# A change to a kernel

A Trainium2 kernel in raw Bass. Each change is traced through the code before it is run; then its result is given, and at the end why.

## The inputs

From the reference program:

~~~python
D_MODEL = 1024
BATCH = 1
SEQ = 256
DEPTH = 1
N_META = 16
D_SSD = D_MODEL
D_CONF = D_MODEL
D_MIX = D_SSD + D_CONF
SSD_HEADDIM = 64
SSD_HEADS = D_SSD // SSD_HEADDIM
SSD_GROUPS = 4
SSD_HPG = SSD_HEADS // SSD_GROUPS
SSD_STATE = 128
SSD_CONV = 4
SSD_CHUNK = 128
D_XBC = D_SSD + 2 * SSD_GROUPS * SSD_STATE
CONF_KERNEL = 31
D_IN = D_SSD + D_XBC + SSD_HEADS + 2 * D_CONF
PEER_HEADS = 8
PEER_NKEYS = 128
PEER_EXPERTS = PEER_NKEYS * PEER_NKEYS
PEER_DKEY = 256
PEER_TOPK = 16
PEER_BLOCK = 256
EPS = 1e-5
DEPTH_2 = 2
CHUNK = 64
Q_BLOCK = 128
N_MIXERS = 3
NEG_INF = -1e30
REL_BUCKETS = 32
REL_MAX_DIST = 128
REL_HEADS = 16
D_FF = 2816
A_HEADS = 8
A_HD = 64
A_VD = 2 * A_HD
B_HEADS = 16
B_Q_RANK = 256
B_KV_RANK = 256
B_VD = 64
IDX_HEADS = 8
IDX_DIM = 64
TOPK_MAX = 256
C_Q_HEADS = 16
C_KV_HEADS = 2
C_GROUP = C_Q_HEADS // C_KV_HEADS
C_HD = 64
WINDOW = 128
WINDOW_CHUNKS = -(-WINDOW // CHUNK)
C_BEHIND = WINDOW_CHUNKS * CHUNK
_drawn_inputs = setup_inputs
def setup_inputs(seed=0):
    out = dict(first_inputs(seed))
    for name, value in second_inputs(seed + 1).items():
        if name != "x":
            out[name + "_2"] = value
    return out
def setup_inputs(seed=0):
    import zlib
    import numpy as np
    out = dict(_drawn_inputs(seed))
    spreads = {}
    factors = {'ssd_D': 2.938, 'conf_ln_b': 2.92, 'b_q_norm_2': 8.0}
    for name, (base, spread) in spreads.items():
        noise = np.random.default_rng([zlib.crc32(name.encode()), seed]).standard_normal(out[name].shape)
        drawn = base * np.exp(spread * noise) if base else spread * noise
        out[name] = __import__('jax').numpy.asarray(drawn.astype(out[name].dtype))
    for name, factor in factors.items():
        out[name] = (out[name] * factor).astype(out[name].dtype)
    return out
~~~

## The kernel

This version passes the check below. Parts that the changes do not touch are left out, as marked.

~~~python
from contextlib import ExitStack
import numpy as np
import concourse.bass as bass
from concourse import mybir
F32 = mybir.dt.float32
F32R = mybir.dt.float32r
BF16 = mybir.dt.bfloat16
U32 = mybir.dt.uint32
ALU = mybir.AluOpType
ACT = mybir.ActivationFunctionType
AX = mybir.AxisListType.X
P = 128
D = 1024
KD = D // P
SEQ = 256
META = 16
T = META + SEQ
RING = 4
FF_CHUNKS = 2816 // P
SLOT = KD * P
PARTS = 2
# ... lines 22 to 37 left out
BUCKETS = 32
GATED_AT = HEADS * TILE_W + 4 * T + TILE_W + 3 * REL + HEADS * P + HEADS
PHASES = [
    ("conf", 16, 8, 16, 4), ("xbc", 16, 8, 16, 4), ("z", 8, 8, 8, 4),
    ("mix_out", 16, 8, 8, 2), ("query", 16, 8, 16, 4),
    ("down", 128, 8, 128, 4), ("up", 128, 8, 0, 4),
    ("ffn1_in", 44, 8, 44, 4), ("ffn1_out", 24, 8, 8, 4),
# ... lines 45 to 51 left out
UNIT0, OUT0, UNITS, SPLIT0 = {}, {}, {}, {}
_u = _o = _v = 0
for _name, _units, _m, _outs, _nb in PHASES:
    UNIT0[_name], OUT0[_name], UNITS[_name], SPLIT0[_name] = _u, _o, _units, _v
# ... lines 56 to 68 left out
CON = {}
_c = 0
for _name, _n in [("ident", P), ("mean_d", P), ("ones", P), ("mean_256", P), ("mean_64", P),
# ... lines 72 to 75 left out
def shape_constants():
    i = np.arange(P)
    con = np.zeros((P, N_CON), np.float32)
    put = lambda name, m: con.__setitem__((slice(None), slice(CON[name], CON[name] + m.shape[1])), m)
    put("ident", np.eye(P))
    put("mean_d", np.full((P, P), 1 / D))
# ... lines 82 to 90 left out
    chunk = np.concatenate([np.zeros(META), 1 + np.arange(SEQ) // 64])
# ... lines 92 to 96 left out
    half, exact = BUCKETS // 2, BUCKETS // 4
    large = exact + (np.log(np.maximum(n, 1).astype(np.float32) / np.float32(exact))
                     / np.float32(np.log(128 / exact)) * np.float32(half - exact)).astype(np.int32)
    bucket = np.where(rel > 0, half, 0) + np.where(n < exact, n, np.minimum(large, half - 1))
    onehot = (np.arange(BUCKETS)[:, None] == bucket[None, :]).astype(np.float32)
    return con, mask, onehot
def build(nc, a, out):
    h_spill = nc.dram_tensor("h_spill", (P, KD, SEQ), F32, kind="Internal").ap()
    bias_rows = nc.dram_tensor("bias_rows", (HEADS, P * REL), F32, kind="Internal").ap()
    with ExitStack() as ctx:
        def sb(name, shape, dt=F32):
            return ctx.enter_context(nc.sbuf_tensor(name, shape, dt))
        def sem(name):
            return ctx.enter_context(nc.semaphore(name))
        with nc.sbuf_tensor("router", [P, KD * T], F32) as router:
            pass
        h = sb("h", [P, KD, T])
        with nc.sbuf_tensor("diff", [P, 2, 4, P], F32) as diff:
# ... lines 115 to 117 left out
        with nc.sbuf_tensor("hots", [P, KD * T], F32) as hots:
            pass
        with nc.sbuf_tensor("hid_parts", [P, 4, SEQ], F32R) as hid_parts:
# ... lines 121 to 124 left out
        with nc.sbuf_tensor("ring_lo", [P, RING, SLOT], F32R) as ring_lo:
            pass
        ring = sb("ring", [P, RING, SLOT])
        w_hi = sb("w_hi", [P, RING, SLOT], F32R)
# ... lines 129 to 133 left out
        ps = ctx.enter_context(nc.psum_tensor("ps", [P, 8, 512], F32))
        ident = con[:, CON["ident"]:CON["ident"] + P]
# ... lines 136 to 153 left out
        def bc(v, axis, n):
            shape = list(v.shape)
            shape.insert(axis, n)
            return v.unsqueeze(axis).broadcast_to(shape)
# ... lines 158 to 163 left out
        unit_done = sem("unit_done")
        acc_free = sem("acc_free")
        h_ready = sem("h_ready")
        hw_ready, sq_ready = sem("hw_ready"), sem("sq_ready")
# ... lines 168 to 185 left out
        with nc.sbuf_tensor("before", [P, GATED_AT], F32):
            with nc.sbuf_tensor("gated_hi", [P, FF_CHUNKS, T], F32R) as gated_hi:
                with nc.sbuf_tensor("gated_lo", [P, FF_CHUNKS, T], F32R) as gated_lo:
                    pass
        big = sb("big", [P, P * SEQ])
        m1 = Carve(big, P * SEQ)
        glu = m1(KD, CONF_TAPS - 1 + T)
        pair_at = m1.at
        pair_a, pair_g = m1(2, T), m1(2, T)
        state_at = m1.at
        raw = m1(4, SSD_TAPS - 1 + T)
        conv = m1(4, T)
        xbc = m1(16, T)
        z = m1(KD, SEQ)
        mix = m1(16, SEQ)
        y = mix[:, 0:KD, :]
        conf = mix[:, KD:2 * KD, :]
        hw_mix = m1(KD, T)
        w_dt = m1(KD, HEADS)
        dt_rows = m1(12, T)
        dt_tok = m1(3, 2 * HEADS)
        cum = m1(3, 3 * HEADS)
        dta_rows = m1(2, HEADS * P)
        xdt = m1(3, D)
        b_tok = m1(2, GROUPS * P)
        ecs, dec_l = m1(2, 512), m1(2, 512)
        m1.at = state_at
        state = m1(2, D)
        m1.at = pair_at
        cs_c = m1(2, 512)
        m1.at = pair_at
        gate_std = m1(GROUPS, SEQ)
        gate_rstd = gate_std
# ... lines 219 to 224 stand in the diff
        SAFE = m2.at // SEQ // RING
        scores = m2(2, HEADS, KEYS)
        rt = Carve(router, KD * T)
        top_v, top_f = rt(2, TOPK), rt(2, TOPK)
        cand = rt(TOPK, TOPK)
        pick_a, pick_b = rt(TOPK, TOPK), rt(TOPK, TOPK)
        pos_f = rt(2, TOPK)
        exp_1, exp_2, gate = rt(2, P), rt(2, P), rt(2, P)
        gsum = rt(2, PEER_HEADS)
        ht = Carve(hots, KD * T)
        hot_b, hot_a = ht(8, P), ht(8, P)
        zeros = ht(1, P)[:, 0, :]
        m3 = Carve(big, P * SEQ)
        bias = m3(HEADS, TILE_W)
        up_a, up_b = m3(2, T), m3(2, T)
        mask = m3(1, TILE_W)
        top = m3.at
        u_rows = m3(2, REL)
        onehot = m3(1, REL)
        bias_cols = m3(HEADS, P)
        rel_w = m3(1, HEADS)
        m3.at = top
        q_a, k_a, v_a = m3(KD, T), m3(KD, T), m3(KD, T)
        v_tok = m3(3, D)
        soft = m3(4, TILE_W + META)
        p_t0, p_t1 = m3(2, T), m3(2, SEQ + P)
        o_a = m3(KD, T)
        small = m3(1, 80)
        m3.at = top
        lat = m3(4, T)
        k_idx = m3(1, T)
        w_idx = m3(1, SEQ)
        w_tok = m3(2, 8)
        q_idx = m3(4, SEQ)
        q_abs = m3(2 * HEADS, SEQ)
        soft_b = m3(2, TILE_W)
        pb_0, pb_1 = m3(2, SEQ), m3(2, SEQ + P)
        relu = m3(2, TILE_W)
        sel = m3(1, TILE_W)
        top8 = m3(1, 16)
        small_b = m3(1, 64)
        g_b = m3(1, 2)
        v_b = m3(3, D)
        o_b = m3(KD, SEQ)
        sel_bf = sb("sel_bf", [P, TILE_W], BF16)
        wdt_loaded, pads_clear = sem("wdt_loaded"), sem("pads_clear")
        dt_mm, dt_abs, dt_exp, dt_u, dt_log, dt_done, dt_turned, dt_copied = [
            sem(n) for n in ("dt_mm", "dt_abs", "dt_exp", "dt_u", "dt_log", "dt_done", "dt_turned", "dt_copied")]
        sig_ready = sem("sig_ready")
        xconv_ready, xbc_ready, z_ready = sem("xconv_ready"), sem("xbc_ready"), sem("z_ready")
        cum_mm, cum_exp = sem("cum_mm"), sem("cum_exp")
        dta_spread = sem("dta_spread")
        turned, xdt_done, btok_done, xdtd_done = sem("turned"), sem("xdt_done"), sem("btok_done"), sem("xdtd_done")
        state_mm, state_done = sem("state_mm"), sem("state_done")
        x_mm, ecs_done, dec_in, dec_done, m_done, cs_done, y_mm, y_done = [
            sem(n) for n in ("x_mm", "ecs_done", "dec_in", "dec_done", "m_done", "cs_done", "y_mm", "y_done")]
        gated_y, gsq_done, gstat, gstd_done = sem("gated_y"), sem("gsq_done"), sem("gstat"), sem("gstd_done")
        mean_mm, centred, csq_done, var_mm, cstd_done, ln_in, mix_ready = [
            sem(n) for n in ("mean_mm", "centred", "csq_done", "var_mm", "cstd_done", "ln_in", "mix_ready")]
        conf_done = sem("conf_done")
        keys_loaded, s_mm, s_done, xn_ready = [
# ... lines 286 to 291 stand in the diff
        meta_loaded = sem("meta_loaded")
        rel_loaded, cols_ready, u_mm, u_copied, bias_loaded, bias_ready = [
            sem(n) for n in ("rel_loaded", "cols_ready", "u_mm", "u_copied", "bias_loaded", "bias_ready")]
        silu_ready, gated_ready = sem("silu_ready"), sem("gated_ready")
        qk_sq, qk_stat, qk_std, qk_ready, v_turned, v_copied = [
            sem(n) for n in ("qk_sq", "qk_stat", "qk_std", "qk_ready", "v_turned", "v_copied")]
        lam_in, lam_mm, lam_exp = sem("lam_in"), sem("lam_mm"), sem("lam_exp")
        logits_mm, soft_in, soft_exp, p_ready, p_turned, p_copied, o_mm, o_copied = [
            sem(n) for n in ("logits_mm", "soft_in", "soft_exp", "p_ready", "p_turned", "p_copied", "o_mm", "o_copied")]
        o_sq, o_stat, o_std, o_ready = sem("o_sq"), sem("o_stat"), sem("o_std"), sem("o_ready")
        lat_sq, lat_stat, lat_std, lat_done = [
            sem(n) for n in ("lat_sq", "lat_stat", "lat_std", "lat_done")]
        w_turned, idx_mm, relu_done, sel_ready = [
            sem(n) for n in ("w_turned", "idx_mm", "relu_done", "sel_ready")]
        qa_sq, qa_stat, qa_std, qa_ready = [
            sem(n) for n in ("qa_sq", "qa_stat", "qa_std", "qa_ready")]
        b_logits, b_soft_in, b_exp, b_p_ready, b_turned, b_copied, b_o_mm, b_o_ready = [
            sem(n) for n in ("b_logits", "b_soft_in", "b_exp", "b_p_ready", "b_turned", "b_copied", "b_o_mm", "b_o_ready")]
        part_mm, score_step = sem("part_mm"), sem("score_step")
        hi_done = sem("hi_done")
        split_done = sem("split_done")
        hid_hi_done, hid_split, h_spilled, h_back, xn_raw, gated_raw, gated_hi_done, hwf_ready = [
            sem(n) for n in ("hid_hi_done", "hid_split", "h_spilled", "h_back", "xn_raw", "gated_raw", "gated_hi_done", "hwf_ready")]
        u_stored = [sem("u_stored_0"), sem("u_stored_1")]
        def hid_sq(k):
            return glu[:, k, 0:SEQ]
        block = ctx.enter_context(nc.Block())
        def part_high(eng, name, it, c):
            u = UNIT0[name] + c
            eng.wait_ge(slot_loaded[u % RING], (it + (u // RING + 1)) * 16)
            nc.scalar.activation(w_hi[:, u % RING, :], ring[:, u % RING, :], ACT.Copy).then_inc(hi_done, 1)
        def part_low(eng, name, it, c):
            u, v = UNIT0[name] + c, SPLIT0[name] + c
            eng.wait_ge(hi_done, it * 4 + (v + 1))
            eng.tensor_tensor(ring_lo[:, u % RING, :], ring[:, u % RING, :], w_hi[:, u % RING, :].bitcast(F32),
                              ALU.subtract).then_inc(split_done, 1)
# ... lines 328 to 333 left out
        def _(sp):
            def load_unit(name, i, s):
                w = a[name]
                m, c = w.shape[2], w.shape[3]
                src = w[i] if isinstance(i, int) else w[bass.ds(i, 1)].rearrange("a p k c -> (a p) k c")
                sp.dma_start(ring[:, s, 0:m * c], src.rearrange("p k c -> p (k c)")).then_inc(slot_loaded[s], 16)
            def stream(name, first=0, last=None):
                u0, n = UNIT0[name], UNITS[name]
                with sp.Fori(first, last or n // RING) as it:
                    for s in range(RING):
                        sp.wait_ge(unit_done, it * RING + (u0 + s - RING + 1))
                        load_unit(name, it * RING + s, s)
            sp.dma_start(h[:, :, META:T], a["x"]).then_inc(h_loaded, 16)
            sp.dma_start(h[:, :, 0:META], a["meta"]).then_inc(h_loaded, 16)
            sp.dma_start(vec[:, :], a["vec"]).then_inc(vec_loaded, 16)
            sp.dma_start(con[:, :], a["con"]).then_inc(con_loaded, 16)
            sp.dma_start(w_heads[:, :, :].rearrange("p k c -> p (k c)"), a["w_heads"]).then_inc(con_loaded, 16)
            sp.dma_start(w_dt.rearrange("p k c -> p (k c)"), a["w_dt"]).then_inc(wdt_loaded, 16)
            for s in range(RING):
                load_unit("conf", s, s)
            stream("conf", 1)
            for name in ("xbc", "z", "mix_out"):
                stream(name)
            sp.wait_ge(hw_ready, 8 * NORM["peer"] + 8)
            sp.dma_start(keys_t.rearrange("p k c -> p (k c)"), a["keys"]).then_inc(keys_loaded, 16)
            sp.wait_ge(acc_free, OUT0["mix_out"] + KD)
            sp.dma_start(h_spill, h[:, :, META:T]).then_inc(h_spilled, 16)
            stream("query")
            stream("down")
            stream("up", 0, 1)
            sp.wait_ge(route_turned, 1)
            sp.wait_ge(h_spilled, 16)
# ... lines 366 to 376 stand in the diff
            for i, (part, n) in enumerate([(p, k) for p, n in (("b_lat", 4), ("b_idx", 1), ("b_uq", 9), ("b_uv", 2))
                                           for k in range(n)]):
                u = UNIT0["b_in"] + i
                sp.wait_ge(unit_done, u - RING + 1)
                load_unit(part, n, u % RING)
            for name in ("b_out", "ffn4_in", "ffn4_out"):
                stream(name)
            sp.wait_ge(acc_free, OUT0["ffn4_out"] + KD)
            sp.dma_start(out, h[:, :, META:T]).then_inc(stored, 16)
            sp.wait_ge(stored, 16)
        @block.tensor
        def _(pe):
            def acc_bank(b, n):
                return ps[:, b, 0:n]
            def whole(u_it, s, bank_out, rhs, k0=0, start=True, stop=True):
                pe.wait_ge(slot_loaded[s], u_it * 16)
                for k in range(KD):
                    last = nc.tensor.matmul(bank_out, ring[:, s, k * P:(k + 1) * P], rhs(k0 + k),
                                            start=start and k == 0, stop=stop and k == KD - 1)
                last.then_inc(unit_done, 1)
            def split(units, b, bank_out, hi, lo, m=KD, k0=0, start=True, stop=True):
                pe.wait_ge(split_done, units)
                for k in range(m):
                    w = slice(k * P, (k + 1) * P)
                    nc.tensor.matmul(bank_out, w_hi[:, b, w], hi(k0 + k), start=start and k == 0, stop=False)
                    nc.tensor.matmul(bank_out, w_hi[:, b, w], lo(k0 + k), start=False, stop=False)
                    last = nc.tensor.matmul(bank_out, ring_lo[:, b, w], hi(k0 + k), start=False, stop=stop and k == m - 1)
                last.then_inc(unit_done, 1)
            def normed(c0, c1=T):
                return lambda k: hw_hi[:, k, c0:c1], lambda k: hw_lo[:, k, c0:c1]
# ... lines 407 to 416 left out
            def straight(name, i, parts, n, banks=4):
                bank_wait(name, i, banks)
                u = UNIT0[name] + i
                split(SPLIT0[name] + i + 1, u % RING, acc_bank(i % banks, n), *parts)
            def loop_8(name, parts, n):
                u0, o0 = SPLIT0[name], OUT0[name]
                pe.wait_ge(acc_free, o0)
                with pe.Fori(0, UNITS[name] // RING) as it:
# ... lines 425 to 427 left out
            def loop_3(name, parts, n):
                u0, o0 = SPLIT0[name], OUT0[name]
                pe.wait_ge(acc_free, o0)
                with pe.Fori(0, UNITS[name] // 12) as it:
# ... lines 432 to 436 left out
            def loop_pair(name, rhs, n):
                u0, o0 = UNIT0[name], OUT0[name]
                pe.wait_ge(acc_free, o0)
                with pe.Fori(0, UNITS[name] // RING) as it:
# ... lines 441 to 452 left out
            def turn_dt():
                pe.wait_ge(dt_done, 1)
                for c, (t0, n) in enumerate(CHUNKS):
                    for i, row in enumerate((10, 11)):
                        at0 = (2 * c + i) * HEADS
                        last = nc.tensor.transpose(ps[0:n, 6, at0:at0 + HEADS], dt_rows[0:HEADS, row, t0:t0 + n],
                                                   ident[0:HEADS, 0:HEADS])
# ... lines 460 to 469 left out
            def turn_chunk(c):
                t0, n = CHUNKS[c]
                pe.wait_ge(xbc_ready, 16)
                for half in range(2):
                    if c >= 1:
                        pe.wait_ge(xdt_done, 2 * (c - 1) + half + 1)
                    for i in range(4):
                        last = nc.tensor.transpose(ps[0:n, 5 + half, i * P:(i + 1) * P], xbc[:, 4 * half + i, t0:t0 + n], ident)
                    last.then_inc(turned, 1)
                if c < 2:
# ... lines 480 to 483 left out
                    for g in range(GROUPS):
                        last = nc.tensor.transpose(ps[0:n, 7, g * P:(g + 1) * P], xbc[:, 8 + g, t0:t0 + n], ident)
# ... lines 486 to 578 left out
                for b in range(4):
                    i = 4 * t + b
                    pe.wait_ge(acc_free, OUT0["query"] + (16 if t else 4 * b + 4))
                    if i >= 2:
                        pe.wait_ge(s_done, i - 1)
                    for j in range(4):
                        last = nc.tensor.matmul(ps[:, 5 + i % 2, j * P:(j + 1) * P], q_t[:, 4 * b + j, t * P:(t + 1) * P],
                                                keys_t[:, 4 * b + j, :], start=True, stop=True)
                    last.then_inc(s_mm, 1)
            pe.wait_ge(xn_ready, KD)
            loop_8("down", normed(META), SEQ)
            pe.wait_ge(route_done, 1)
            for i, v in enumerate((exp_1, exp_2, gate)):
                for t in range(2):
                    dst = ps[:, 4 + (2 * i + t) // 4, ((2 * i + t) % 4) * P:((2 * i + t) % 4 + 1) * P]
                    last = nc.tensor.transpose(dst, v[:, t, :], ident)
            last.then_inc(route_turned, 1)
            def gates(n, b, first):
                pe.wait_ge(hot_dve, n + 1)
                pe.wait_ge(hot_act, n + 1)
                if not first:
                    pe.wait_ge(gated_hid, n - 1)
                for i in range(4):
                    last = nc.tensor.matmul(ps[:, 6 + b, i * P:(i + 1) * P], hot_b[:, 4 * b + i, :],
                                            hot_a[:, 4 * b + i, :], start=True, stop=True)
                last.then_inc(gates_mm, 1)
            gates(0, 0, True)
            gates(1, 1, True)
            with pe.Fori(1, SEQ // 8) as it:
                gates(it * 2, 0, False)
# ... lines 609 to 630 stand in the diff
                for half in range(2):
                    if hd >= 1:
                        pe.wait_ge(u_copied, hd)
                    last = nc.tensor.matmul(ps[:, 5 + half, 0:REL // 2], bias_cols[0:BUCKETS, hd, :],
                                            onehot[0:BUCKETS, 0, half * (REL // 2):(half + 1) * (REL // 2)],
                                            start=True, stop=True)
                last.then_inc(u_mm, 1)
            def ffn(f, c0):
                n = NORM[f"ffn{f}"]
                stats(f"ffn{f}", c0)
                pe.wait_ge(hw_ready, 8 * n)
                loop_8(f"ffn{f}_in", normed(c0), T - c0)
                pe.wait_ge(gated_ready, FF_CHUNKS * f)
                gated = (lambda k: gated_hi[:, k, c0:T], lambda k: gated_lo[:, k, c0:T])
                if f > 1:
                    loop_3(f"ffn{f}_out", gated, T - c0)
                    return
                for e in range(UNITS["ffn1_out"]):
                    if e % 3 == 0:
                        pe.wait_ge(acc_free, OUT0["ffn1_out"] + max(e // 3 - 3, 0))
                    split(SPLIT0["ffn1_out"] + e + 1, e % RING, acc_bank(e // 3 % 4, T), *gated,
                          m=(KD, KD, FF_CHUNKS - 2 * KD)[e % 3], k0=KD * (e % 3), start=e % 3 == 0, stop=e % 3 == 2)
                    if e < HEADS:
                        bias_row(e)
            ffn(1, 0)
            stats("a", 0)
            pe.wait_ge(hw_ready, 8 * NORM["a"])
            for e in range(16):
                straight("a_in", e, normed(0), T)
            for i in range(16):
# ... lines 661 to 669 left out
            for half in range(2):
                for c, (t0, n) in enumerate(CHUNKS):
                    i = 3 * half + c
                    pe.wait_ge(acc_free, OUT0["a_in"] + 16 + 4 * half + 4)
                    if i >= 2:
                        pe.wait_ge(v_copied, i - 1)
                    for j in range(4):
                        last = nc.tensor.transpose(ps[0:n, 5 + i % 2, j * P:(j + 1) * P], v_a[:, 4 * half + j, t0:t0 + n], ident)
# ... lines 678 to 692 left out
            def a_value(hd):
# ... lines 694 to 700 left out
                nc.tensor.transpose(ps[0:META, 4, 0:META], w[0:META, TILE_W:TILE_W + META], ident[0:META, 0:META])
                nc.tensor.transpose(ps[0:META, 4, META:TILE_1], w[:, 0:META], ident)
                nc.tensor.transpose(ps[0:META, 4, TILE_1:T], w[:, TILE_1:TILE_1 + META], ident).then_inc(p_turned, 1)
                nc.tensor.transpose(ps[:, 5, 0:P], w[:, META:TILE_1], ident)
                nc.tensor.transpose(ps[:, 5, P:2 * P], w[:, TILE_1 + META:TILE_1 + META + P], ident)
                nc.tensor.transpose(ps[:, 5, 2 * P:3 * P], w[:, TILE_1 + META + P:TILE_W], ident).then_inc(p_turned, 1)
# ... lines 707 to 712 left out
                e = slice(hd * P, (hd + 1) * P)
# ... lines 714 to 729 left out
            for e in range(KD):
                bank_wait("a_out", e, 4)
                u = UNIT0["a_out"] + e
# ... lines 733 to 739 left out
            u, o = UNIT0["b_in"] + 4, OUT0["b_in"] + 4
# ... lines 741 to 750 left out
            last.then_inc(unit_done, 1)
# ... lines 752 to 762 left out
            for t in range(2):
                last = nc.tensor.transpose(ps[:, 5, t * 8:(t + 1) * 8], w_idx[0:8, 0, t * P:(t + 1) * P], ident[0:8, 0:8])
            last.then_inc(w_turned, 1)
            pe.wait_ge(lat_done, 2)
            def up_q(j):
                u = UNIT0["b_in"] + 5 + j
# ... lines 769 to 778 left out
                last.then_inc(unit_done, 1)
# ... lines 780 to 805 left out
            u = UNIT0["b_in"] + 14
            for k in range(2):
                pe.wait_ge(slot_loaded[(u + k) % RING], ((u + k) // RING + 1) * 16)
            for c, (t0, n) in enumerate(CHUNKS):
                for half in range(2):
                    o = OUT0["b_in"] + 42 + 2 * c + half
                    pe.wait_ge(acc_free, o - 3)
                    for k in range(2):
                        last = nc.tensor.matmul(ps[0:n, (2 + 2 * c + half) % 4, :], lat[:, 2 + k, t0:t0 + n],
                                                ring[:, (u + k) % RING, half * 512:(half + 1) * 512], start=k == 0, stop=k == 1)
                    if (c, half) == (2, 1):
                        last.then_inc(unit_done, 2)
# ... lines 818 to 833 left out
            def b_value(hd):
# ... lines 835 to 841 left out
                nc.tensor.transpose(ps[0:META, 4, 0:P], w[:, 0:META], ident)
                nc.tensor.transpose(ps[0:META, 4, P:SEQ], w[:, TILE_1:TILE_1 + META], ident).then_inc(b_turned, 1)
                nc.tensor.transpose(ps[:, 5, 0:P], w[:, META:TILE_1], ident)
                nc.tensor.transpose(ps[:, 5, P:2 * P], w[:, TILE_1 + META:TILE_1 + META + P], ident)
                nc.tensor.transpose(ps[:, 5, 2 * P:3 * P], w[:, TILE_1 + META + P:TILE_W], ident).then_inc(b_turned, 1)
# ... lines 847 to 852 left out
                e = slice(hd * 64, (hd + 1) * 64)
# ... lines 854 to 862 left out
            for e in range(KD):
                bank_wait("b_out", e, 4)
                u = UNIT0["b_out"] + e
# ... lines 866 to 868 left out
        def _(dve):
            link, relay = chain(dve, dve_step)
            V_ = nc.vector
            def result(name, i, n, banks=4):
                dve.wait_ge(unit_done, UNIT0[name] + i + 1)
# ... lines 874 to 889 left out
            def add_pair(name, base, c0):
                for j in range(KD):
                    dve.wait_ge(unit_done, UNIT0[name] + 2 * j + 2)
# ... lines 893 to 895 left out
            def add_three(name, base, c0):
                for e in range(UNITS[name]):
                    j = e // 3
                    if e % 3 == 2:
                        dve.wait_ge(unit_done, UNIT0[name] + e + 1)
                        V_.scalar_tensor_tensor(h[:, j, c0:T], ps[:, j % 4, 0:T - c0], 0.5, h[:, j, c0:T],
                                                ALU.mult, ALU.add).then_inc(acc_free, 1)
                    if base is not None or e + 2 < UNITS[name]:
# ... lines 904 to 938 left out
            def conv_taps(task):
                j, part = task // 4, task % 4
                sums = (conf[:, j, :], y[:, j, :])
                for k in range(8 * part, min(CONF_TAPS, 8 * part + 8)):
# ... lines 943 to 950 left out
                if part == 3:
# ... lines 952 to 974 left out
            def copy_dt():
# ... lines 976 to 979 left out
                for c in range(2):
                    V_.tensor_copy(dta_rows[:, c, :].rearrange("p (h l) -> p h l", l=P),
                                   bc(dt_tok[:, 1 + c, HEADS:2 * HEADS], 2, P)).then_inc(dta_spread, 1)
# ... lines 983 to 987 left out
            def scale_x(c):
                n = CHUNKS[c][1]
                for half in range(2):
                    dve.wait_ge(turned, (3 * c if c < 2 else 6) + half + 1)
                    V_.tensor_tensor(xdt[0:n, c, half * 512:(half + 1) * 512].rearrange("p (h d) -> p h d", d=64),
                                     ps[0:n, 5 + half, :].rearrange("p (h d) -> p h d", d=64),
                                     bc(dt_tok[0:n, c, half * 8:half * 8 + 8], 2, 64), ALU.mult).then_inc(xdt_done, 1)
            def keep_state(c):
                dve.wait_ge(state_mm, c + 1)
                for half in range(2):
                    dst = state[:, c, half * 512:(half + 1) * 512]
                    if c == 0:
                        ins = V_.tensor_copy(dst, ps[:, 5 + half, :])
                    else:
                        link(V_.tensor_tensor(dst.rearrange("p (h d) -> p h d", d=64),
                                              state[:, 0, half * 512:(half + 1) * 512].rearrange("p (h d) -> p h d", d=64),
                                              bc(cum[:, 1, 2 * HEADS + 8 * half:2 * HEADS + 8 * half + 8], 2, 64), ALU.mult))
                        ins = V_.tensor_tensor(dst, dst, ps[:, 5 + half, :], ALU.add)
                ins.then_inc(state_done, 1)
                dve.wait_ge(state_done, c + 1)
            def decay_in(i):
# ... lines 1009 to 1013 left out
                link(V_.tensor_tensor(dst, ps[:, 5 + i % 2, :].rearrange("p (r l) -> p r l", l=P),
                                      bc(cum[:, c, 4 * g:4 * g + 4], 2, P), ALU.add))
                V_.tensor_tensor(dst, dst, bc(C("causal"), 1, 4), ALU.add).then_inc(dec_in, 1)
            def decay_out(i):
                dve.wait_ge(dec_done, i + 1)
                dst = dec_l[:, i % 2, :].rearrange("p (r l) -> p r l", l=P)
                V_.tensor_tensor(dst, dst, bc(ps[:, 2 + i % 2, 0:P], 1, 4), ALU.mult).then_inc(m_done, 1)
# ... lines 1021 to 1073 left out
            for half in range(2):
                dve.wait_ge(gstd_done, half + 1)
                for g in (2 * half, 2 * half + 1):
# ... lines 1077 to 1101 left out
            def lookup(dst, place, table, pick):
                step(V_.tensor_tensor(pick, bc(place, 2, TOPK), bc(C("iota", TOPK), 1, TOPK), ALU.is_equal))
                step(V_.tensor_tensor(pick, pick, bc(table, 1, TOPK), ALU.mult))
# ... lines 1105 to 1114 left out
            link(V_.memset(zeros, 0.0))
            for t in range(2):
                dve.wait_ge(s_done, 4 * t + 4)
                for hd in range(PEER_HEADS):
                    for half in range(2):
                        top16(top_v[:, half, :], top_i[:, half, :], scores[:, t, 2 * hd + half, :])
                    step(V_.tensor_copy(top_f[:, :, :], top_i[:, :, :]))
                    step(V_.tensor_tensor(cand, bc(top_v[:, 0, :], 2, TOPK), bc(top_v[:, 1, :], 1, TOPK), ALU.add))
                    span = slice(hd * TOPK, (hd + 1) * TOPK)
# ... lines 1124 to 1137 left out
            with dve.Fori(ahead[0] // RING, UNITS["down"] // RING) as it:
# ... lines 1139 to 1144 left out
            V_.tensor_tensor(g3, g3, bc(sums, 2, TOPK), ALU.mult).then_inc(route_done, 1)
# ... lines 1146 to 1153 left out
                                           ALU.is_equal, ALU.mult)
                ins.then_inc(hot_dve, 1)
            def gate_hidden(n, tok, b):
                dve.wait_ge(gates_mm, n + 1)
                v = (hid[:, :, tok:tok + 4] if isinstance(tok, int) else hid[:, :, bass.ds(tok, 4)]).rearrange("p i t -> p t i")
                V_.tensor_tensor(v, v, ps[:, 6 + b, :].rearrange("p (t i) -> p t i", t=4), ALU.mult).then_inc(gated_hid, 1)
            one_hots(0, 0)
            dve.wait_ge(acc_free, OUT0["up"])
            with dve.Fori(0, SEQ // 8 - 1) as it:
                one_hots(it * 8 + 4, 1)
                gate_hidden(it * 2, it * 8, 0)
                one_hots(it * 8 + 8, 0)
                gate_hidden(it * 2 + 1, it * 8 + 4, 1)
            last_tok = SEQ - 8
            one_hots(last_tok + 4, 1)
            gate_hidden(SEQ // 4 - 2, last_tok, 0)
            gate_hidden(SEQ // 4 - 1, last_tok + 4, 1)
            def hidden_low(it, c):
                dve.wait_ge(hid_hi_done, it * 4 + (c + 1))
                b = c % PARTS
                V_.tensor_tensor(hid_parts[:, 2 + b, :], at(hid, it * 4 + c), hid_parts[:, b, :].bitcast(F32),
                                 ALU.subtract).then_inc(hid_split, 1)
            hidden_low(0, 0)
            hidden_low(0, 1)
            with dve.Fori(0, UNITS["up"] // RING - 1) as it:
                for s in range(RING):
                    low("up", s + 2, it)
                    hidden_low(it, s + 2)
            for s in range(UNITS["up"] - RING, UNITS["up"]):
                low("up", s + 2)
# ... lines 1184 to 1192 stand in the diff
            for j in range(KD):
                V_.scalar_tensor_tensor(h[:, j, META:T], h[:, j, META:T], V("norm_final", j), rstd[:, META:T],
                                        ALU.mult, ALU.mult).then_inc(h_ready, 1)
            dve.wait_ge(rel_loaded, 48)
            V_.tensor_copy(bias_cols[0:BUCKETS, :, :], bc(rel_w[0:BUCKETS, 0, :], 2, P)).then_inc(cols_ready, 1)
            dve.wait_ge(h_ready, 16)
            for k in range(KD):
                gain(VEC["ln_ffn1"], k, 0)
            def ffn(f, c0, base):
                g0 = FF_CHUNKS * (f - 1)
                invert(f"ffn{f}", c0)
                name = f"ffn{f}_in"
                u0 = UNIT0[name]
                with dve.Fori(0, FF_CHUNKS // 2) as it:
                    for s in range(RING):
                        p = s // 2
                        dve.wait_ge(unit_done, it * 4 + (u0 + s + 1))
                        V_.tensor_tensor((up_a, up_b)[s % 2][:, p, c0:T], ps[:, s, 0:T - c0], rstd[:, c0:T],
                                         ALU.mult).then_inc(acc_free, 1)
                        low(name, s + 2, it)
                        if s % 2:
                            n = g0 + p + 1
                            dve.wait_ge(acc_free, it * 4 + (OUT0[name] + s + 1))
                            dve.wait_ge(silu_ready, it * 2 + n)
                            V_.tensor_tensor(up_a[:, p, c0:T], up_a[:, p, c0:T], up_b[:, p, c0:T],
                                             ALU.mult).then_inc(gated_raw, 1)
                            dve.wait_ge(gated_raw, it * 2 + n)
                            hi = at(gated_hi, it * 2 + p)[:, c0:T]
                            V_.tensor_copy(hi, up_a[:, p, c0:T]).then_inc(gated_hi_done, 1)
                            dve.wait_ge(gated_hi_done, it * 2 + n)
# ... lines 1223 to 1247 left out
            for e in range(16, 24):
                V_.tensor_tensor(v_a[:, e - 16, :], result("a_in", e, T), rstd[:, :], ALU.mult).then_inc(acc_free, 1)
                if e + 2 < UNITS["a_in"]:
# ... lines 1251 to 1315 left out
            dve.wait_ge(unit_done, UNIT0["b_in"] + 5)
# ... lines 1317 to 1332 left out
            def query_result(j, b):
                if b < 3:
                    dve.wait_ge(part_mm, 3 * j + b + 1)
                else:
                    dve.wait_ge(unit_done, UNIT0["b_in"] + 6 + j)
# ... lines 1338 to 1367 left out
            for c, (t0, n) in enumerate(CHUNKS):
                for half in range(2):
                    i = 2 * c + half
                    if i < 5:
                        dve.wait_ge(part_mm, 27 + i + 1)
                    else:
                        dve.wait_ge(unit_done, UNIT0["b_in"] + 16)
                    V_.tensor_copy(v_b[0:n, c, half * 512:(half + 1) * 512], ps[0:n, (2 + i) % 4, :]).then_inc(acc_free, 1)
# ... lines 1376 to 1416 left out
        def _(act):
# ... lines 1418 to 1474 left out
            for e in range(8):
# ... lines 1476 to 1478 left out
                if e < 2:
                    n = CHUNKS[e][1]
                    act.wait_ge(turned, 3 * e + 3)
                    A_(b_tok[0:n, e, :], ps[0:n, 7, :], ACT.Copy).then_inc(btok_done, 1)
# ... lines 1483 to 1507 left out
            for i in range(8):
                t, b = i // 4, i % 4
                act.wait_ge(s_mm, i + 1)
                A_(scores[:, t, 4 * b:4 * b + 4, :].rearrange("p j k -> p (j k)"), ps[:, 5 + i % 2, :], ACT.Copy).then_inc(s_done, 1)
            def hidden(first, last):
                with act.Fori(first, last) as it:
                    for s in range(RING):
                        high("down", s + 2, it)
                        act.wait_ge(unit_done, it * RING + (UNIT0["down"] + s + 1))
# ... lines 1517 to 1519 left out
            act.wait_ge(gate_in, 1)
            g = gate.rearrange("p t k -> p (t k)")
            A_(g, g, ACT.Exp).then_inc(gate_exp, 1)
            hidden(SAFE, P // RING)
            def hidden_high(it, c):
                if not (isinstance(it, int) and it * 4 + c < PARTS):
                    act.wait_ge(unit_done, it * 4 + (UNIT0["up"] + c - 1))
                A_(hid_parts[:, c % PARTS, :], at(hid, it * 4 + c), ACT.Copy).then_inc(hid_hi_done, 1)
            def hots_act(n, b, first):
                rows = hot_a[:, 4 * b:4 * b + 4, :].rearrange("p i k -> p (i k)")
                if not first:
                    act.wait_ge(gates_mm, n - 1)
                act.wait_ge(hot_diff, n + 1)
                A_(rows, diff[:, b, :, :].rearrange("p i k -> p (i k)"), ACT.Abs).then_inc(hot_abs, 1)
                act.wait_ge(hot_abs, n + 1)
                A_(rows, rows, ACT.Relu, bias=C("ones", 1), scale=-1.0).then_inc(hot_act, 1)
            act.wait_ge(slots_ready, 1)
            hots_act(0, 0, True)
            hots_act(1, 1, True)
            with act.Fori(1, SEQ // 8) as it:
                hots_act(it * 2, 0, False)
                hots_act(it * 2 + 1, 1, False)
            act.wait_ge(gated_hid, SEQ // 4)
            hidden_high(0, 0)
            hidden_high(0, 1)
            with act.Fori(0, UNITS["up"] // RING - 1) as it:
                for s in range(RING):
                    high("up", s + 2, it)
                    hidden_high(it, s + 2)
            for s in range(UNITS["up"] - RING, UNITS["up"]):
# ... lines 1550 to 1555 stand in the diff
            def store_bias_row(hd):
                act.wait_ge(u_mm, hd + 1)
                if hd >= 2:
                    act.wait_ge(u_stored[hd % 2], 16 * (hd // 2))
                A_(u_rows[:, hd % 2, 0:REL // 2], ps[:, 5, 0:REL // 2], ACT.Copy)
                A_(u_rows[:, hd % 2, REL // 2:REL], ps[:, 6, 0:REL // 2], ACT.Copy).then_inc(u_copied, 1)
                act.wait_ge(u_copied, hd + 1)
                act.dma_start(bias_rows[hd].rearrange("(q r) -> q r", r=REL), u_rows[:, hd % 2, :]).then_inc(u_stored[hd % 2], 16)
            def load_bias():
                act.wait_ge(u_stored[0], 16 * HEADS // 2)
                act.wait_ge(u_stored[1], 16 * HEADS // 2)
                skewed = bias_rows[:, P - 1:P - 1 + P * (REL - 1)].rearrange("h (q r) -> q h r", r=REL - 1)
                act.dma_start(bias[:, :, 0:TILE_1], skewed[:, :, P:P + TILE_1]).then_inc(bias_loaded, 16)
                act.dma_start(bias[:, :, TILE_1:TILE_W], skewed[:, :, 0:T]).then_inc(bias_loaded, 16)
            def ffn(f, c0):
                root(f"ffn{f}", c0, EPS_2)
                o0 = OUT0[f"ffn{f}_in"]
                with act.Fori(0, FF_CHUNKS // 2) as it:
                    for s in range(RING):
                        high(f"ffn{f}_in", s + 2, it)
                        if s % 2 == 0:
                            p = s // 2
                            act.wait_ge(acc_free, it * 4 + (o0 + 2 * p + 1))
                            A_(up_a[:, p, c0:T], up_a[:, p, c0:T], ACT.Silu).then_inc(silu_ready, 1)
                name = f"ffn{f}_out"
                for e in range(UNITS[name]):
                    if f < 4 or e + 2 < UNITS[name]:
                        high(name, e + 2)
                    if e % 3 == 2 and f < 4:
                        j = e // 3
# ... lines 1586 to 1612 left out
            for half in range(2):
                for c, (t0, n) in enumerate(CHUNKS):
                    i = 3 * half + c
                    act.wait_ge(v_turned, i + 1)
                    A_(v_tok[0:n, c, half * 512:(half + 1) * 512], ps[0:n, 5 + i % 2, :], ACT.Copy).then_inc(v_copied, 1)
# ... lines 1618 to 1626 left out
            def a_copy(hd):
                act.wait_ge(p_turned, 2 * hd + 1)
                A_(p_t0[0:META, hd % 2, :], ps[0:META, 4, 0:T], ACT.Copy).then_inc(p_copied, 1)
                act.wait_ge(p_turned, 2 * hd + 2)
                A_(p_t1[:, hd % 2, :], ps[:, 5, 0:SEQ + P], ACT.Copy).then_inc(p_copied, 1)
# ... lines 1632 to 1685 left out
            def b_copy(hd):
                act.wait_ge(b_turned, 2 * hd + 1)
                A_(pb_0[0:META, hd % 2, :], ps[0:META, 4, 0:SEQ], ACT.Copy).then_inc(b_copied, 1)
                act.wait_ge(b_turned, 2 * hd + 2)
                A_(pb_1[:, hd % 2, :], ps[:, 5, 0:SEQ + P], ACT.Copy).then_inc(b_copied, 1)
# ... lines 1691 to 1700 left out
        def _(pool):
# ... lines 1702 to 1704 left out
            nc.gpsimd.tensor_copy(ident_bf[:, :], ident).then_inc(pads_clear, 1)
            for e in range(UNITS["conf"] + UNITS["xbc"] + 3):
                part_low(nc.gpsimd, "conf", 0, e)
            for c in range(2):
# ... lines 1709 to 1713 left out
                nc.gpsimd.tensor_tensor(xdtd[0:n, c, :].rearrange("p (h d) -> p h d", d=64),
                                        xdt[0:n, c, :].rearrange("p (h d) -> p h d", d=64),
                                        bc(cum[0:n, c, HEADS:2 * HEADS], 2, 64), ALU.mult).then_inc(xdtd_done, 1)
            for e in range(4, 8):
                part_low(nc.gpsimd, "z", 0, e)
            for i in range(8):
# ... lines 1720 to 1724 left out
                nc.gpsimd.tensor_tensor(cs_c[:, i % 2, :].rearrange("p (r l) -> p r l", l=P),
                                        ecs[:, i % 2, :].rearrange("p (r l) -> p r l", l=P),
                                        bc(xbc[:, 12 + g, t0:t0 + P], 1, 4), ALU.mult).then_inc(cs_done, 1)
            def distances(n, tok, b, first):
# ... lines 1729 to 1731 left out
                nc.gpsimd.tensor_tensor(diff[:, b, :, :], bc(C("iota"), 1, 4), bc(keys, 2, P),
# ... lines 1733 to 1736 left out
            with pool.Fori(1, SEQ // 8) as it:
# ... lines 1738 to 1740 left out
            nc.gpsimd.tensor_tensor(bias[:, :, :], bias[:, :, :], bc(mask[:, 0, :], 1, HEADS), ALU.add).then_inc(bias_ready, 1)
# ... lines 1742 to 1747 left out
def three_units(w):
    k, n = w.shape
    full = np.concatenate([w, np.zeros((3 * D - k, n), w.dtype)])
# ... lines 1751 to 1753 left out
def layout(i):
# ... lines 1755 to 1760 left out
    a["z"] = cols(w[:, :D])
    a["xbc"] = cols(w[:, D:3 * D])
    a["w_dt"] = w[:, 3 * D:3 * D + HEADS].reshape(KD, P, HEADS).transpose(1, 0, 2).reshape(P, KD * HEADS)
    c = cols(w[:, 3 * D + HEADS:])
# ... lines 1765 to 1770 left out
    a["up"] = f["peer_w_up"][0].reshape(P, P, KD, P)
# ... lines 1772 to 1787 left out
    pad = lambda v: np.concatenate([v, np.zeros((P - v.shape[0],) + v.shape[1:], v.dtype)]).reshape(P, -1)
# ... lines 1789 to 1798 left out
def kernel(**inputs):
# ... lines 1800 to 1809 left out
    return np.ascontiguousarray(r.results[0]["out_0_dram"].transpose(2, 1, 0).reshape(1, SEQ, D))
~~~

## The check

Each version is built for the chip and then run in the instruction-level simulator with its race detector on. The run must end, and the outputs must be finite and agree with the reference within bounds. A version can fail by a data race, a semaphore race, a deadlock, NaN or inf, wrong values, a read of memory that it has not written, or a refusal by the build. The simulator fills memory that was never written with NaN and refuses most reads of bytes that still belong to an earlier tile.

## Change 1, to the kernel above

~~~diff
--- before.py
+++ after.py
@@ -219,6 +219,7 @@
         xdtd = Carve(sq[:, :, :].rearrange("p k t -> p (k t)"), KD * T)(2, D)
         hid = big[:, :].rearrange("p (i t) -> p i t", t=SEQ)
         m2 = Carve(big, P * SEQ)
+        y_tok = m2(2, D)
         m2.at = P * SEQ - HEADS * (SEQ + KEYS + 2 * KEYS)
         q_t = m2(16, SEQ)
         keys_t = m2(16, KEYS)
@@ -286,6 +287,7 @@
             sem(n) for n in ("keys_loaded", "s_mm", "s_done", "xn_ready")]
         gate_in, gate_exp, route_done, route_turned = [
             sem(n) for n in ("gate_in", "gate_exp", "route_done", "route_turned")]
+        y_tok_ready, y_tok_half = sem("y_tok_ready"), sem("y_tok_half")
         gates_mm, gated_hid, y_acc = sem("gates_mm"), sem("gated_hid"), sem("y_acc")
         slots_ready = sem("slots_ready")
         hot_dve, hot_act, hot_diff, hot_abs = [sem(n) for n in ("hot_dve", "hot_act", "hot_diff", "hot_abs")]
@@ -366,11 +368,12 @@
             sp.dma_start(h[:, :, META:T], h_spill).then_inc(h_back, 16)
             sp.dma_start(h[:, :, 0:META], a["meta_2"]).then_inc(meta_loaded, 16)
             stream("up", 1)
-            sp.wait_ge(y_acc, 1)
+            stream("ffn1_in", 0, 1)
+            sp.wait_ge(y_acc, KD)
             sp.dma_start(mask[:, 0, :], a["mask"]).then_inc(rel_loaded, 16)
             sp.dma_start(onehot[0:BUCKETS, 0, :], a["onehot"]).then_inc(rel_loaded, 16)
             sp.dma_start(rel_w[0:BUCKETS, 0, :], a["rel"]).then_inc(rel_loaded, 16)
-            stream("ffn1_in")
+            stream("ffn1_in", 1)
             stream("ffn1_out")
             for name in ("a_in", "a_out", "ffn2_in", "ffn2_out", "ffn3_in", "ffn3_out"):
                 stream(name)
@@ -609,22 +612,32 @@
                 gates(it * 2 + 1, 1, False)
             pe.wait_ge(acc_free, OUT0["ffn1_in"])
             pe.wait_ge(gated_hid, SEQ // 4)
-            for b in range(4):
-                nc.tensor.matmul(ps[:, b, :], zeros, bc(zeros, 1, 4), start=True, stop=False, skip_group_check=True)
-            with pe.Fori(0, UNITS["up"] // RING) as it:
+            def up_unit(it, s, start, stop):
+                b = s % PARTS
+                pe.wait_ge(split_done, it * 4 + (SPLIT0["up"] + s + 1))
+                pe.wait_ge(hid_split, it * 4 + (s + 1))
+                for t in range(2):
+                    for part, weight in ((b, w_hi), (b, ring_lo), (2 + b, w_hi)):
+                        for half in range(2):
+                            last = nc.tensor.matmul(ps[:, 2 * t + half, :], hid_parts[:, part, t * P:(t + 1) * P],
+                                                    weight[:, s, half * 512:(half + 1) * 512],
+                                                    start=start and (part, weight) == (b, w_hi),
+                                                    stop=stop and part == 2 + b)
+                last.then_inc(unit_done, 1)
+            for s in range(RING):
+                up_unit(0, s, s == 0, False)
+            with pe.Fori(1, UNITS["up"] // RING - 1) as it:
                 for s in range(RING):
-                    b = s % PARTS
-                    pe.wait_ge(split_done, it * 4 + (SPLIT0["up"] + s + 1))
-                    pe.wait_ge(hid_split, it * 4 + (s + 1))
-                    for j in range(KD):
-                        w = slice(j * P, (j + 1) * P)
-                        for weight, part in ((w_hi, b), (w_hi, 2 + b), (ring_lo, b)):
-                            last = nc.tensor.matmul(ps[:, j // 2, (j % 2) * SEQ:(j % 2 + 1) * SEQ], weight[:, s, w],
-                                                    hid_parts[:, part, :], start=False, stop=False, skip_group_check=True)
-                    last.then_inc(unit_done, 1)
-            for b in range(4):
-                last = nc.tensor.matmul(ps[:, b, :], zeros, bc(zeros, 1, 4), start=False, stop=True, skip_group_check=True)
-            last.then_inc(y_acc, 1)
+                    up_unit(it, s, False, False)
+            for s in range(RING):
+                up_unit(UNITS["up"] // RING - 1, s, False, s == RING - 1)
+            for j in range(KD):
+                pe.wait_ge(y_tok_ready, j // 4 + 1)
+                pe.wait_ge(y_tok_half, j // 4 + 1)
+                for t in range(2):
+                    last = nc.tensor.transpose(ps[:, 4 + j // 2, (j % 2) * SEQ + t * P:(j % 2) * SEQ + (t + 1) * P],
+                                               y_tok[:, t, j * P:(j + 1) * P], ident)
+                last.then_inc(y_acc, 1)
             stats("final", META)
             def bias_row(hd):
                 pe.wait_ge(cols_ready, 1)
@@ -1184,9 +1197,12 @@
                 if s + 2 < UNITS["up"]:
                     hidden_low(0, s + 2)
             dve.wait_ge(h_back, 16)
-            dve.wait_ge(y_acc, 1)
+            dve.wait_ge(unit_done, UNIT0["up"] + UNITS["up"])
+            for half in range(2):
+                V_.tensor_copy(y_tok[:, 1, half * 512:(half + 1) * 512], ps[:, 2 + half, :]).then_inc(y_tok_ready, 1)
             for j in range(KD):
-                V_.tensor_tensor(h[:, j, META:T], ps[:, j // 2, (j % 2) * SEQ:(j % 2 + 1) * SEQ], h[:, j, META:T],
+                dve.wait_ge(y_acc, j // 2 * 2 + 2)
+                V_.tensor_tensor(h[:, j, META:T], ps[:, 4 + j // 2, (j % 2) * SEQ:(j % 2 + 1) * SEQ], h[:, j, META:T],
                                  ALU.add).then_inc(h_ready, 1)
             invert("final", META)
             dve.wait_ge(meta_loaded, 16)
@@ -1550,6 +1566,9 @@
                 high("up", s + 2)
                 if s + 2 < UNITS["up"]:
                     hidden_high(0, s + 2)
+            act.wait_ge(unit_done, UNIT0["up"] + UNITS["up"])
+            for half in range(2):
+                A_(y_tok[:, 0, half * 512:(half + 1) * 512], ps[:, half, :], ACT.Copy).then_inc(y_tok_half, 1)
             squares("final", META, h_ready, 0)
             root("final", META, EPS_1)
             squares("ffn1", 0, h_ready, 8)
~~~

### Trace

1. The diff, hunk by hunk:
   - `y_tok = m2(2, D)`: 2048 floats per partition at offset 0 of `big`.
   - Two semaphores, `y_tok_ready` and `y_tok_half`.
   - SP: the first four `ffn1_in` units load before the `y_acc` wait, which becomes `KD`. The rest follow from trip 1.
   - PE: `up` swaps operands, with tokens on PSUM partitions and banks `2 * t + half`. The zero matmuls go. Sixteen transposes write banks 4 to 7, and `y_acc` rises eight times.
   - DVE: copies banks 2 and 3 to `y_tok[:, 1]`, then adds from banks 4 to 7 into `h`.
   - ACT: copies banks 0 and 1 to `y_tok[:, 0]`.

2. Space and placement. `m2.at = P * SEQ - HEADS * ...` is reassigned right after the new carve, so `q_t`, `keys_t` and `SAFE` keep their values. `big` does not grow. The bytes are floats 0 to 2047, which are `hid` chunks 0 to 7, since each chunk has 256 tokens.

3. Does `y_tok` overwrite live `hid`? ACT writes floats 0 to 1023 (chunks 0 to 3) and DVE writes 1024 to 2047 (chunks 4 to 7).
   - Both first wait `unit_done >= UNIT0["up"] + UNITS["up"]`.
   - PE waited on `hid_split` for every unit, and `hidden_low` waited on `hid_hi_done`, so both engines' reads of those chunks precede the writes.
   - Later `m3` data shares the start of `big`: `bias` begins at 0. `load_bias` waits for all `u_stored`, which follow bias rows issued on PE after the transposes. Closed.

4. Operands of `up_unit`. `a["up"]` is `reshape(P, P, KD, P)`, so a slot has experts on partitions and 1024 model columns on the free axis.
   - The stationary operand `hid_parts[:, part, t*P:(t+1)*P]` is [128 experts, 128 tokens]; the moving operand is [128 experts, 512 columns].
   - The Trainium skill's PSUM page allows 512 fp32 columns per bank, and each output fills exactly one.
   - The old order computed W.T @ hid; the new one computes hid.T @ W, its transpose.
   - All three parts, `w_hi`, `ring_lo` and `hid_parts`, are F32R as before. The product set is high·high, high·low and low·high, as before.

5. Accumulation flags by hand. For unit 0, `b = 0`.
   - The list is (0, `w_hi`), (0, `ring_lo`), (2, `w_hi`). `start` is true only for the first entry, since `ring_lo` is another handle and 2 differs from 0. Each of the four banks gets one start before its other writes.
   - Units 1, 2 and 3 have start false, as do trips 1 to 30.
   - The final call has `it = 31`, `s = 3`, `b = 1`; stop is true for part 3, the last entry, in each bank.
   - The PSUM page says a start clears a whole bank × quadrants; only one group lives in each bank, so none destroys another. Dropping `skip_group_check=True` suits this.

6. Trip counts. The peeled trip uses 0, `Fori(1, 31)` covers 1 to 30, then 31 is peeled: 128 `unit_done` increments. For unit 127, `31 * 4 + SPLIT0 + 3 + 1` is `SPLIT0 + 128`, and the `hid_split` wait is 128. Both match the producers, which the diff leaves alone.

7. Is there a deadlock around the early weight load? `high("up", s + 2)` and `low` run on to units 128 and 129, which are `ffn1_in` 0 and 1, before either copy.
   - Were those units loaded only after `y_acc`, ACT would wait for SP, SP for PE, and PE for `y_tok_half`: a cycle. `stream("ffn1_in", 0, 1)` is there for this.
   - The phases before `ffn1_in` sum to 16+16+8+16+16+128+128 = 328, a multiple of four, so its slots are 0 to 3.
   - The loads wait `unit_done` at 325, 326, 327 and 328, all reached by `up` alone. The second stream starts at trip 1 with wait 329. Order and counts stay contiguous.
   - Ring reuse is protected by those same waits. Closed.

8. Copies and transposes. For `j = 0..3`, PE waits 1 on both semaphores and reads columns 0 to 511; for `j = 4..7` it waits 2. Both token halves are therefore written first.
   - The output column is `(j % 2) * SEQ + t * P`, at most 384, ending at 512. The result is [model row, token], matching `h[:, j, META:T]`.
   - Operands and identity are F32, and the output is F32 in PSUM: legal.

9. Banks during that handoff. DVE reads 2 and 3, ACT reads 0 and 1, and PE writes 4 to 7. For bank 4, DVE waits `y_acc >= 2`, so both `j = 0` and `j = 1` are finished. For `j = 6, 7` it waits 8. No add reads a bank still being transposed into.
   - Earlier users of 6 and 7 are closed by `gated_hid, SEQ // 4`. The routing transposes in 4 and 5 precede the gates; the gates wait on `hot_dve` and `hot_act`, built from those turned values.

10. Could `ffn1_in` overwrite banks 0 to 3 before the copies read them? PE's last waits are 2 on both copy semaphores, and its loop follows them. Closed. In the other direction, the first `up` write waits `acc_free >= OUT0["ffn1_in"]`; `up` has no outputs, so this covers every `down` result.

11. SP's mask, one-hot and relative-weight loads overwrite later `hid` chunks. They now wait `y_acc >= 8`, after all units and transposes, hence after every `hid` read. `h_back` is waited before the additions, as before.

12. What follows the transposes on PE is `stats("final", META)`. Could it write one of banks 4 to 7 while DVE still adds from it? Its inputs come from ACT squares, which depend on `h_ready`.
   - If it accumulates column by column into such a bank, the square of `j = 0` would not order it against later adds. That would be a bank conflict, or an overwrite of a transposed result.
   - Waiting for all eight squares first would close it. The body of `stats`, its bank and its wait granularity are left out, so the question stays open and no fault follows from printed lines.

13. Weighing. Layout, start and stop flags, semaphore counts, the reordered load and `y_tok` lifetime all close. The riskiest visible new access is `y_tok` over `hid`, closed by the two `unit_done` waits. The leading residual risk is the unseen statistics bank against the new reads of banks 4 to 7, which would appear as a data race. The forecast is a pass, with that reservation.

Verdict before the run: it passes the check (chance of passing: 62 in 100).

### Result

The version failed with a data race.

~~~text
PsumBankConflict: PSUM bank conflict (core 0): PE WRITE(ps) and the earlier DVE READ(ps) both use PSUM bank 4, partitions 0-31, and nothing orders them: the earlier instruction is DVE instruction #1717 and engine PE is only synchronized with DVE instructions through #1716.
Prior Instruction I-9692 : DVE TensorTensor wait:S[y_acc]>=2 out=[dt.float32@h_set+288:[[2176, 128], [1, 256]]] in=[dt.float32@ps_set+2304:[[4096, 128], [1, 256]], dt.float32@h_set+288:[[2176, 128], [1, 256]]] op=AluOpType.add  update:S[h_ready]++1
Current Instruction I-3261 :  PE Matmult wait:S[sq_ready]>=17 out=[dt.float32@ps_set+2064:[[4096, 128], [1, 256]]] in=[dt.float32@sq_set+16:[[2176, 128], [1, 256]], dt.float32@con_set+128:[[1282, 128], [1, 128]]] start_tensor_calc=True stop_tensor_calc=False tile_size=(128, 128) tile_position=(0, 0) 
~~~

## Trying a fix

Step 12 found this: PE's statistics matmul, waiting only `sq_ready` >= 17, writes bank 4, while DVE #1717, the `j = 1` add behind `y_acc` >= 2, reads it; PE knows DVE through #1716. PE needs `h_ready` >= `KD` before `stats("final", META)`, clearing banks 4 to 7.

~~~diff
--- before.py
+++ after.py
@@ -639,4 +639,5 @@
                                                y_tok[:, t, j * P:(j + 1) * P], ident)
                 last.then_inc(y_acc, 1)
+            pe.wait_ge(h_ready, KD)
             stats("final", META)
             def bias_row(hd):
~~~

The eight adds are the first increments of `h_ready`, as `squares("final", META, h_ready, 0)` and DVE's later wait for 16 show, so the new wait puts every read of banks 4 to 7 before the statistics. The adds need only transposes that PE has already issued, so no cycle forms. The remaining risk is a second fault behind this one, in the `y_tok` overlay or the numerics; both looked closed in the printed lines. Chance of passing: 88 in 100.

The patched version passed the check.

The run confirms that `pe.wait_ge(h_ready, KD)` removes the conflict; the patched version was not run on a chip. It cures the fault with more order than needed: `j = 0` and `j = 1` alone use bank 4, so 2 covers the reported write and "needs" overstates `KD`; the body of `stats` is left out. The six later adds can no longer overlap the statistics. "The adds need only transposes" is false: they also wait `h_back`. Still no cycle forms, because SP issues that load before `stream("up", 1)` and waits for none of the adds before it.

## Why change 1 failed

The rule is in the message and in the Trainium skill's PSUM page: a TensorE write and a VectorE read in one bank × quadrant at once raise `PSUM_COLLISION`, whichever columns they touch. Here columns 256 to 271 overlap as well. Before the change the adds read banks 0 to 3, so the statistics bank was not among them. A chip would be harmed whenever the two accesses meet in time, and also when the write lands first, since the `j = 1` add would then read statistics in columns 256 to 271.

The trace in hindsight. Step 12 posed exactly this question, down to the `j = 0` square not ordering later adds, then left it: "the question stays open and no fault follows from printed lines". Step 13 forecast a pass on that. The step let an unknown bank count for the change, while the printed lines leaned the other way. Banks 0 to 3 serve the unit accumulators (`acc_bank(i % banks, n)`), and the old final adds read `ps[:, j // 2, ...]`, also banks 0 to 3, with `stats("final", META)` next on PE. A statistics bank outside them was therefore likely, and the change moved the adds onto 4 to 7. No added line made PE wait for an add: its last new waits are on `y_tok_ready` and `y_tok_half`.

Step 9 checked DVE's reads against the transposes, not against the next PE write after them. Step 11's "hence after every `hid` read" holds, and the patched version showed no second fault.

To carry over. When a change moves a result to other PSUM banks, check, for each new bank, the next TensorE write to the same quadrants of it against the last read there, and require that waits, direct or through other engines, order the write after that read. A wait reached through one column's result orders that column's read and the earlier ones on the same engine, not the later ones.
